# A change to a kernel

A Trainium2 kernel in Tile. Each change is traced through the code before it is run; then its result is given, and at the end why.

## The reference

~~~python
import jax, jax.numpy as jnp
from jax import lax
import numpy as np
D_MODEL = 1024
BATCH = 1
SEQ = 2048
DEPTH = 1
CHUNK = 64
POOL_WIDTH = D_MODEL // 2
POOL_GROUPS = 4
POOL_GROUP_DIM = POOL_WIDTH // POOL_GROUPS
POOL_WINDOWS = (2, 4, 8, 16)
CONV_WIDTH = D_MODEL // 2
CONV_K = 31
D_FF = 4 * D_MODEL
IN_COLS = POOL_WIDTH + 2 * CONV_WIDTH + 2 * D_MODEL
EPS = 1e-6
kernel_name = "hybrid_pool_conformer_conv_gated_block"
def rmsnorm(x, g):
    xf = x.astype(jnp.float32)
    y = xf * lax.rsqrt(jnp.mean(xf * xf, axis=-1, keepdims=True) + EPS)
    return (y * g.astype(jnp.float32)).astype(x.dtype)
def layernorm(x, g, b):
    xf = x.astype(jnp.float32)
    mu = jnp.mean(xf, axis=-1, keepdims=True)
    var = jnp.mean(jnp.square(xf - mu), axis=-1, keepdims=True)
    y = (xf - mu) * lax.rsqrt(var + EPS)
    return (y * g.astype(jnp.float32) + b.astype(jnp.float32)).astype(x.dtype)
def trailing_mean_minus_self(u, window):
    uf = u.astype(jnp.float32)
    c = jnp.cumsum(uf, axis=1)
    c_prev = jnp.pad(c, ((0, 0), (window, 0), (0, 0)))[:, : u.shape[1], :]
    count = jnp.minimum(jnp.arange(1, u.shape[1] + 1, dtype=jnp.float32), float(window))
    mean = (c - c_prev) / count[None, :, None]
    return (mean - uf).astype(u.dtype)
def pool_mixer(u, pool_w, pool_scale, w_pool_out):
    groups = jnp.split(u, POOL_GROUPS, axis=-1)
    pooled = jnp.stack([trailing_mean_minus_self(g, w) for g, w in zip(groups, POOL_WINDOWS)], axis=2)
    mixed = jnp.einsum('bsgc,gcd->bsgd', pooled, pool_w)
    mixed = mixed.reshape(u.shape) * pool_scale
    return mixed @ w_pool_out
def conformer_conv(glu_in, conv_w, conv_b, ln_g, ln_b, w_conv_out):
    a, gate = jnp.split(glu_in, 2, axis=-1)
    v = a * jax.nn.sigmoid(gate)
    rhs = conv_w.astype(v.dtype)[:, None, :]
    v = lax.conv_general_dilated(v, rhs, window_strides=(1,), padding=[(CONV_K - 1, 0)],
                                 dimension_numbers=('NWC', 'WIO', 'NWC'),
                                 feature_group_count=CONV_WIDTH) + conv_b
    v = layernorm(v, ln_g, ln_b)
    v = jax.nn.silu(v)
    return v @ w_conv_out
def setup_inputs(seed: int = 0) -> dict:
    key = jax.random.key(seed)
    ks = jax.random.split(key, 20)
    L, D = DEPTH, D_MODEL
    nrm = lambda k, shape, fan_in: jax.random.normal(k, shape, jnp.float32) * (fan_in ** -0.5)
    gain = lambda k, shape: 1.0 + 0.05 * jax.random.normal(k, shape, jnp.float32)
    return {
        "x": jax.random.normal(ks[0], (BATCH, SEQ, D), jnp.float32),
        "norm_mix_pre": gain(ks[1], (L, D)),
        "w_in": nrm(ks[2], (L, D, IN_COLS), D),
        "pool_w": nrm(ks[3], (L, POOL_GROUPS, POOL_GROUP_DIM, POOL_GROUP_DIM), POOL_GROUP_DIM),
        "pool_scale": gain(ks[4], (L, POOL_WIDTH)),
        "w_pool_out": nrm(ks[5], (L, POOL_WIDTH, D), POOL_WIDTH),
        "conv_w": nrm(ks[6], (L, CONV_K, CONV_WIDTH), CONV_K),
        "conv_b": 0.02 * jax.random.normal(ks[7], (L, CONV_WIDTH), jnp.float32),
        "conv_ln_g": gain(ks[8], (L, CONV_WIDTH)),
        "conv_ln_b": 0.02 * jax.random.normal(ks[9], (L, CONV_WIDTH), jnp.float32),
        "w_conv_out": nrm(ks[10], (L, CONV_WIDTH, D), CONV_WIDTH),
        "w_o": nrm(ks[11], (L, D, D), D),
        "norm_mix_post": gain(ks[12], (L, D)),
        "norm_mlp_pre": gain(ks[13], (L, D)),
        "w_up": nrm(ks[14], (L, D, D_FF), D),
        "w_down": nrm(ks[15], (L, D_FF, D), D_FF),
        "norm_mlp_post": gain(ks[16], (L, D)),
    }
def reference(x, norm_mix_pre, w_in, pool_w, pool_scale, w_pool_out, conv_w, conv_b,
              conv_ln_g, conv_ln_b, w_conv_out, w_o, norm_mix_post, norm_mlp_pre,
              w_up, w_down, norm_mlp_post):
    for l in range(DEPTH):
        h = rmsnorm(x, norm_mix_pre[l])
        proj = h @ w_in[l]
        u_pool, u_glu, g_a, g_b = jnp.split(
            proj, [POOL_WIDTH, POOL_WIDTH + 2 * CONV_WIDTH, POOL_WIDTH + 2 * CONV_WIDTH + D_MODEL], axis=-1)
        branch_a = pool_mixer(u_pool, pool_w[l], pool_scale[l], w_pool_out[l])
        branch_b = conformer_conv(u_glu, conv_w[l], conv_b[l], conv_ln_g[l], conv_ln_b[l], w_conv_out[l])
        merged = jax.nn.sigmoid(g_a) * branch_a + jax.nn.sigmoid(g_b) * branch_b
        x = x + rmsnorm(merged @ w_o[l], norm_mix_post[l])
        h = rmsnorm(x, norm_mlp_pre[l])
        f = jnp.square(jax.nn.relu(h @ w_up[l])) @ w_down[l]
        x = x + rmsnorm(f, norm_mlp_post[l])
    return x
_drawn_inputs = setup_inputs
def setup_inputs(seed=0):
    import zlib
    import numpy as np
    out = dict(_drawn_inputs(seed))
    spreads = {}
    factors = {'conv_b': 3.583, 'conv_ln_b': 6.818}
    for name, (base, spread) in spreads.items():
        noise = np.random.default_rng([zlib.crc32(name.encode()), seed]).standard_normal(out[name].shape)
        drawn = base * np.exp(spread * noise) if base else spread * noise
        out[name] = __import__('jax').numpy.asarray(drawn.astype(out[name].dtype))
    for name, factor in factors.items():
        out[name] = (out[name] * factor).astype(out[name].dtype)
    return out
~~~

## The kernel

This version passes the check below. Parts that the changes do not touch are left out, as marked.

~~~python
from contextlib import ExitStack, contextmanager, nullcontext
import concourse.bass as bass
import concourse.tile as tile
from concourse import mybir
from concourse._compat import with_exitstack
from concourse.masks import make_identity
F32 = mybir.dt.float32
F32R = mybir.dt.float32r
I32 = mybir.dt.int32
AF = mybir.ActivationFunctionType
ALU = mybir.AluOpType
NOSYNC = mybir.DependencyInfo(mybir.DependencyClass.NoSync, mybir.DependencyReason.SCHED_ONLY)
P = 128
D = 1024
SEQ = 2048
T = 512
G = T // P
TB = 1024
NB = SEQ // TB
DC = D // P
CPS = DC // 2
CW = 512
CC = CW // P
TAPS = 31
DFF = 4096
SLABS = DFF // D
WINDOWS = (2, 4, 8, 16)
HALO = 16
EPS = 1e-6
AHEAD = 260
# ... lines 31 to 34 left out
C_PSC = 8
# ... lines 36 to 38 left out
C_POST = 24
C_MPRE = 32
C_MPOST = 40
C_CNT = 48
C_CW = C_CNT + 4 * HALO
NCONST = C_CW + CC * TAPS
# ... lines 45 to 53 stand in the diff
def block_kernel(
    ctx: ExitStack,
    tc: tile.TileContext,
    xt: bass.AP,
    xm: bass.AP,
    w_in: bass.AP,
    w_pool: bass.AP,
    w_po: bass.AP,
# ... lines 62 to 67 left out
):
# ... lines 69 to 71 left out
    PS = dict(space=bass.MemoryType.PSUM)
    p_const = pool("const", 1)
    p_dram = pool("dram", 1, space=bass.MemoryType.DRAM)
    p_sm = pool("psm", 2)
    p_wr = pool("pwr", 4)
# ... lines 77 to 82 left out
    def nm(s):
        seq[0] += 1
        return f"{s}_{seq[0]}"
    def mk(pl, tag, dt=F32, shape=(P, TB)):
        return pl.tile(list(shape), dt, tag=tag, name=nm(tag))
    def dram(tag, shape=(P, TB), dt=F32):
        return p_dram.tile(list(shape), dt, tag=nm(tag), name=nm(tag))
    def two(ap):
        return ap.rearrange("p (c t) -> p c t", c=2)
    def per_token(ap):
        return ap.unsqueeze(1).to_broadcast([P, 2, T])
    def add(o, a, b):
        return nc.vector.tensor_tensor(o, a, b, op=ALU.add)
    def sub(o, a, b):
        return nc.vector.tensor_tensor(o, a, b, op=ALU.subtract)
    def mul(o, a, b):
        return nc.vector.tensor_tensor(o, a, b, op=ALU.mult)
    def load(o, src):
        return nc.sync.dma_start(o, src)
    def aside(o, src):
# ... lines 103 to 108 stand in the diff
        return i
    def ordered(i):
        to = marks.get(mybir.EngineType.PE)
        if to is not None:
            tc.add_manual_dep(i.ins, to.name, NOSYNC, reason="main line")
        return i
    @contextmanager
    def behind():
        traced = nc.cur_bb.bb.instructions
        last, at = traced[-1], dict(marks)
        yield
        start = next(k for k in reversed(range(len(traced))) if traced[k] is last) + 1
        for i in traced[start:]:
            to = at.get(i.engine, at.get(mybir.EngineType.PE))
# ... lines 123 to 129 left out
    nc.gpsimd.memset(inv_d, 1.0 / D)
    inv_c = p_const.tile([P, 1], F32, tag="invc", name="inv_c")
    nc.gpsimd.memset(inv_c, 1.0 / CW)
    vd = [dram("vd", (P, TAPS - 1 + SEQ)) for _ in range(CC)]
    ud = [dram("ud", (P, HALO + SEQ)) for _ in range(CC)]
    def clear_halos():
        zero = mk(p_ws, "ws")[:, : TAPS - 1]
        nc.gpsimd.memset(zero, 0.0)
        for c in range(CC):
            load(vd[c][:, : TAPS - 1], zero)
            load(ud[c][:, :HALO], zero[:, :HALO])
    sad, sbd, mad, x1d = (
        {(b, c, t): dram(tag) for b in range(NB) for c in range(CPS) for t in (0, 1)}
        for tag in ("sad", "sbd", "mad", "x1d")
    )
    yd, zd, mxd = (
        {(b, c, p): dram(tag, dt=dt) for b in range(NB) for c in range(CC) for p in parts}
        for tag, dt, parts in (("yd", F32, (0,)), ("zd", F32, (0,)), ("mxd", F32, (0,)))
    )
    fd, lod = {}, {}
    def col(i):
        return cst[:, i : i + 1]
    def split(src, pl, tag):
        hi = mk(pl, tag, F32R)
        lo = mk(pl, tag, F32R)
        nc.scalar.copy(hi, src)
        sub(lo, src, f32(hi))
        return hi, lo
    def split_w(src, n=TB, low=None):
        hi = mk(p_wh, "wh", F32R)
        lo = mk(p_wl, "wl", F32R)
        nc.scalar.copy(hi[:, :n], src[:, :n])
        if low is None:
            sub(lo[:, :n], src[:, :n], f32(hi[:, :n]))
        else:
            load(f32(lo), low)
        return hi, lo
    ahead = [AHEAD]
    def load_w(src, key):
        with tc.high_priority(offset=ahead[0]):
            raw = mk(p_wr, "wr")
            load(raw, src)
            known = kept.get((key, "low"))
            w = split_w(raw) if known is None else None
            if key is None:
                return w
        if w is None:
            with tc.high_priority(offset=260):
                w = split_w(raw, low=known)
        if known is None:
            kept[key, "low"] = dram("kept")
            later.append((kept[key, "low"], f32(w[1])))
        return w
# ... lines 183 to 192 left out
    def matmuls(ps, w, at, rhs, start=True, stop=True, main=True):
        order = passes(len(rhs))
        for n, (wp, k, xp) in enumerate(order):
            i = nc.tensor.matmul(
                ps,
                w[wp][:, (at + k) * P : (at + k + 1) * P],
                rhs[k][xp],
                start=start and n == 0,
                stop=stop and n == len(order) - 1,
                skip_group_check=True,
            )
            if main and n == 0:
                ordered(i)
        return i
    def psum(lab):
        return ps_mm.tile([P, TB], F32, tag="mm", name=nm(lab))
    def cell_rhs(cells):
        return [
            tuple(part[:, c * T : (c + 1) * T] for part in cell) for cell in cells for c in (0, 1)
        ]
    def product(ps, w, cells, start=True, stop=True):
        rhs = cell_rhs(cells)
        i = [matmuls(ps[:, q * T : (q + 1) * T], w, 4 * q, rhs, start, stop) for q in (0, 1)]
        mark(i[1])
    def weight_parts(src, key, b, keep, raw):
        s = {}
        def get(q):
            if q not in raw:
                raw[q] = mk(p_wr, "wr")
                load(raw[q], src[q])
            return raw[q]
        def minus(a, b, op=sub):
# ... lines 225 to 227 left out
        def source(i):
            if i in (1, 2, 4):
                return get({1: 0, 2: 1, 4: 3}[i])
            if (key, i, "sum") in kept and b:
                if ("s", i) not in raw:
                    raw["s", i] = mk(p_wr, "wr")
                    load(raw["s", i], kept[key, i, "sum"])
                return raw["s", i]
            if i == 7:
                return minus(get(0), get(2))
            if i in (5, 6) and 1 not in s:
                s[1] = minus(get(2), get(3), add)
            if i == 6:
                s[2] = minus(s[1], get(0))
# ... lines 242 to 244 left out
            return minus(get(1), s[2])
        def save(i, what, tile):
            kept[key, i, what] = dram("kept")
            later.append((kept[key, i, what], f32(tile)))
        def part(i):
            with tc.high_priority(offset=ahead[0]):
                for q in {1: (0,), 2: (1,), 4: (3,), 7: (0, 2), 5: (2, 3), 6: (2, 3, 0), 3: (1,)}[i]:
                    if (key, i, "sum") not in kept or not b:
# ... lines 253 to 265 stand in the diff
                if keep == "sums" and i not in (1, 2, 4):
                    save(i, "sum", t)
            return w
        return part
    def token_parts(ops, raw, pl, tag, tmp):
        def minus(a, b):
            o = mk(*tmp)
            sub(o, a, b)
# ... lines 274 to 276 left out
        def both(i, cells):
            ops[i] = []
            for j in J:
                ops[i].append(split(cells(j), pl, tag))
                yield
        t1, t2 = {}, {}
        def first(j):
# ... lines 284 to 290 left out
        yield from both(5, first)
# ... lines 292 to 295 left out
    class Parts:
# ... lines 297 to 301 left out
        def some(self, raw, n):
            self.raw = raw
            for _ in range(n):
                self.step()
        def need(self, i):
            while len(self.ops.get(i, ())) < 2:
                next(self.gen)
            return self.ops[i]
    class Octet:
        def __init__(self, src, u, b, parts, sink, lab, keep=None, raw=None):
            self.parts, self.sink, self.lab = parts, sink, lab
            self.raw = raw or {}
            self.weight = weight_parts(src[u], (lab, u), b, keep, self.raw)
            self.ps = {}
# ... lines 316 to 322 stand in the diff
            if then is not None:
                self.parts.need(then)
            acc = {1: "x", 2: "z", 6: "x", 5: "y", 7: "x", 3: "y", 4: "x"}[i]
            if i in (1, 2, 5):
                self.ps[acc] = psum(self.lab)
            ps = self.ps[acc]
            product(ps, w, cells, start=i in (1, 2, 5), stop=i in (2, 3, 4))
            flush()
            if i == 1:
                self.s1 = self.held(ps)
                if self.s2 is not None:
                    self.sink(0, 0, self.s2, self.s1)
            elif i == 2 and self.s1 is None:
                self.s2 = self.held(ps)
            elif i == 2:
                self.sink(0, 0, ps, self.s1)
            elif i == 6:
                self.s6 = self.held(ps)
            elif i == 5:
                self.s5 = self.held(ps)
            elif i == 7:
                self.sink(1, 1, ps, self.s5)
            elif i == 3:
                self.sink(0, 1, ps, self.s6)
            else:
                self.sink(1, 0, ps, None)
            bg()
    def run_octets(octets, bg):
# ... lines 351 to 357 stand in the diff
        return mk(p_sm, tag, dt, (P, 2 * G))[:, :n]
    def root_acc(st, ss, inv_n, at=0, start=None, stop=True):
        for g in range(G):
            nc.tensor.matmul(
                st[:, at + g : at + g + 1], ss[:, g * P : (g + 1) * P], inv_n,
                start=start is None or (start and g == 0), stop=stop, skip_group_check=True,
            )
    def root_psum():
        return mk(ps_rb, "rb", F32, (P, T))
# ... lines 367 to 417 left out
    def spread_dve(y, tmp):
        yh, yl = small("sp", G, F32R), small("sq", G, F32R)
        nc.vector.tensor_copy(yh, y)
        sub(yl, y, f32(yh))
# ... lines 422 to 424 left out
        for i, part in enumerate((yh, yl)):
            nc.vector.tensor_tensor(
                dg[:, i * T : (i + 1) * T].rearrange("p (g q) -> p g q", g=G),
                f32(ident).unsqueeze(1).to_broadcast([P, G, P]),
                f32(part).unsqueeze(2).to_broadcast([P, G, P]),
# ... lines 430 to 432 left out
    def spread_pe(dg, w=None):
        rb = mk(ps_rb, "rb", F32, (P, T))
        if isinstance(dg, tuple):
# ... lines 436 to 449 left out
        with tc.high_priority(offset=URGENT):
# ... lines 451 to 464 left out
        def add(self, src, scale=1.0):
            sq = mk(*self.tmp)
            nc.scalar.activation(sq, src, AF.Square, scale=scale)
            if self.ss is None:
                self.ss = sq
            else:
                add(self.ss, self.ss, sq)
# ... lines 472 to 483 left out
    BIG, TR = (p_big, "big"), (p_tr, "tr")
    W = HALO + TB
    def tr(dt=F32):
        return mk(*TR, dt)
# ... lines 488 to 497 left out
    def lazily(make):
        kept = {}
        def get(c, t):
            if (c, t) not in kept:
                kept[c, t] = make(c, t)
            return kept[c, t]
# ... lines 504 to 544 left out
        before = traced[-1]
# ... lines 546 to 552 left out
    def first_octet():
        raw, cells = {}, {}
        def raw_cell(c, t):
            hi, lo = mk(*BIG, F32R), mk(*BIG, F32R)
# ... lines 557 to 591 left out
        def gated(t, ps, sg):
            o = scaled(t, ps)
            mul(o, o, sg)
            for i in (0, 1):
                at = TAPS - 1 + t * T
                load(vd[i][:, at : at + T], o[:, i * T : (i + 1) * T])
        LOW = {0: 1, 1: 2, 3: 4}
        with tc.high_priority(offset=URGENT), in_turn():
            load(cst, params)
            for what in ((0, 0), 0, (1, 0), (2, 0), 1, (3, 0), 2, 3) + ORDER_X[CPS:]:
                if isinstance(what, tuple):
                    load_x(0, x0, (what,))
                else:
                    raw[what] = mk(p_wr, "wr")
# ... lines 606 to 618 left out
            for c in range(CPS):
                raw_cell(c, 1)
            sqs = first_squares(1)
            for u, q in ((1, 0), (1, 1), (2, 1), (2, 0)):
                ahead_raw[u - 1][q] = mk(p_wr, "wr")
                load(ahead_raw[u - 1][q], w_in[u, q])
        b00 = block(0, 0)
        with tc.high_priority(offset=URGENT), in_turn():
            first_spread(0, y)
        b10 = block(1, 0)
        with tc.high_priority(offset=URGENT), in_turn():
# ... lines 630 to 634 left out
        with tc.high_priority(offset=URGENT), in_turn():
            first_spread(1, y)
            for _ in range(4):
# ... lines 638 to 640 left out
        with tc.high_priority(offset=URGENT), in_turn():
# ... lines 642 to 645 left out
    def first_parts(ops):
        def make(c, t):
            x = x0[c, t]
            with tc.high_priority(offset=URGENT) if t else nullcontext():
                for i in (0, 1):
                    s = slice(i * T, (i + 1) * T)
                    nc.vector.scalar_tensor_tensor(
                        x[:, s], x[:, s], col(C_PRE + 2 * c + i), r0[t], op0=ALU.mult, op1=ALU.mult
                    )
            return x
        return token_parts(ops, lazily(make), *BIG, TR)
    r_in = {}
    def in_stats(b):
        r = mk(p_ss, "r", F32, (P, W))[:, :TB]
        for t in (0, 1):
            st = yield from token_squares(b, t)
            yield 1
            def got(_, rb):
                nc.scalar.copy(r[:, t * T : (t + 1) * T], rb)
            yield from spread_steps(root_dve(st, mean=1.0 / D), TR, 4, got)
        r_in[b] = r
    def input_parts(b, ops):
        x = load_x(b, {})
        r = r_in[b]
        def make(c, t):
            gained(x[c, t], x[c, t], C_PRE, c)
            mul(two(x[c, t]), two(x[c, t]), per_token(r[:, t * T : (t + 1) * T]))
            return x[c, t]
        yield from token_parts(ops, lazily(make), *BIG, TR)
    def block_out(a, b):
# ... lines 676 to 682 stand in the diff
            sg = {}
            def sink(m, t, ps, s):
                g = block_out(ps, s)
                if m == 0:
                    sg[t] = g if s is not None else tr()
                    mark(nc.scalar.activation(sg[t], g, AF.Sigmoid))
                else:
                    sg[t, 1] = g
                if t in sg and (t, 1) in sg:
                    o = sg[t]
                    mul(o, o, sg[t, 1])
                    for i in (0, 1):
                        at = TAPS - 1 + b * TB + t * T
                        load(vd[2 * u + i][:, at : at + T], o[:, i * T : (i + 1) * T])
            return Octet(w_in, u, b, parts, sink, "glu", "sums", raw[u - 1] if not b else None)
        return [one(u) for u in ((0, 1) if b else (1,))]
    def pool_in(b, parts, raw=None):
        def sink(m, t, ps, s):
            o = block_out(ps, s)
            if o is ps:
                o = tr()
                mark(nc.scalar.copy(o, ps))
            for i in (0, 1):
                at = HALO + b * TB + t * T
                load(ud[2 * m + i][:, at : at + T], o[:, i * T : (i + 1) * T])
        return [Octet(w_in, 2, b, parts, sink, "pool", "sums", raw)]
    def gate(b, parts, at, to, lab, keep):
        def one(u):
            def sink(m, t, ps, s):
                g = block_out(ps, s)
                o = tr() if g is ps else g
                mark(nc.scalar.activation(o, g, AF.Sigmoid))
                store(to[b, u + 2 * m, t], o)
            return Octet(w_in, at + u, b, parts, sink, lab, keep)
        return [one(0), one(1)]
    sums = {}
    def conv_steps(b, groups, ahead=True):
        def get(c):
            v = window(TAPS - 1 + TB)
            load(v, vd[c][:, b * TB : b * TB + TAPS - 1 + TB])
            return v
        v = None
        for c in groups:
            if v is None:
                v = get(c)
                yield 1
            nv = None
            acc = mk(p_y, "y")
            for k in range(TAPS):
                wk = col(C_CW + c * TAPS + k)
                if k == 0:
                    nc.vector.tensor_scalar(
                        acc, v[:, :TB], wk, col(C_CB + c), op0=ALU.mult, op1=ALU.add
                    )
                else:
                    nc.vector.scalar_tensor_tensor(
                        acc, v[:, k : k + TB], wk, acc, op0=ALU.mult, op1=ALU.add
                    )
                if ahead and k == 15 and c != groups[-1]:
                    nv = get(c + 1)
                yield
            v = nv
            if c == 0:
                sums[b] = mk(p_ss, "sm")
                nc.vector.tensor_copy(sums[b], acc)
            else:
                add(sums[b], sums[b], acc)
            load(yd[b, c, 0], acc)
            yield
    def norm_steps(b, lag):
        yield 3
        sh, sl = split(sums[b], *TR)
# ... lines 755 to 757 left out
        def prefetch(c):
            y[c] = tr()
# ... lines 760 to 762 left out
        for t in (0, 1):
            s = slice(t * T, (t + 1) * T)
            rb = mk(ps_rb, "rb", F32, (P, T))
            nc.tensor.matmul(rb, ones, sh[:, s], start=True, stop=False)
            nc.tensor.matmul(rb, ones, sl[:, s], start=False, stop=True)
            nc.scalar.activation(mu[:, s], rb, AF.Copy, scale=1.0 / CW)
        yield 1
        ss = mk(p_ss, "sm")
        for c in range(CC):
            if c + 2 < CC:
                prefetch(c + 2)
            sub(y[c], y[c], mu)
            load(yd[b, c, 0], y[c])
            sq = ss if c == 0 else tr()
# ... lines 777 to 783 left out
        halves = [ss[:, t * T : (t + 1) * T] for t in (0, 1)]
        def got(t, rb):
            nc.scalar.copy(r[:, t * T : (t + 1) * T], rb)
        yield from inv_rms_steps(halves, inv_c, TR, lag, got)
# ... lines 788 to 790 left out
        for c in range(CC + 1):
            if c < CC:
                if c + 1 < CC:
                    prefetch(c + 1)
                mul(y[c], y[c], r)
                sg[c] = tr()
                nc.scalar.activation(
                    sg[c], y[c], AF.Sigmoid, scale=col(C_LG + c), bias=col(C_LB + c)
                )
                nc.scalar.activation(
                    y[c], y[c], AF.Identity, scale=col(C_LG + c), bias=col(C_LB + c)
                )
            if c:
                mul(y[c - 1], y[c - 1], sg[c - 1])
# ... lines 805 to 815 stand in the diff
            load(s, ud[g][:, b * TB : b * TB + W])
            load(u, ud[g][:, HALO + b * TB : HALO + b * TB + TB])
            return s, u
        s, u = get(0)
        yield 1
        for g in range(CC):
            w, m = WINDOWS[g], 1
            while m < w:
                lo = HALO - (w - 2 * m)
                s2 = window(W) if alone or m in (2, 8) else mk(p_ss, "r", F32, (P, W))
                add(s2[:, lo:], s[:, lo:], s[:, lo - m : W - m])
                s, m = s2, 2 * m
                yield
            if b == 0:
                mul(
                    s[:, HALO : HALO + w],
                    s[:, HALO : HALO + w],
                    cst[:, C_CNT + g * HALO : C_CNT + g * HALO + w],
                )
# ... lines 835 to 853 stand in the diff
        return hi, lo
    def parted(hi, lo):
        nc.scalar.copy(hi, f32(lo))
        sub(lo, f32(lo), f32(hi))
        return hi, lo
    def fetch(d, b):
        with tc.high_priority(offset=60):
            cells = [cell_of(d[b, c, 0], (BIG, BIG)) for c in range(CC)]
            return [parted(*c) for c in cells]
    def fetch_spread(d, b):
        homes = [BIG] * CC + [(p_ws, "ws")] * 2 + [TR] * 2
        cells = [cell_of(d[b, c, 0], (homes[c], homes[CC + c])) for c in range(CC)]
        return [parted(*c) for c in cells]
    def half(cells, t):
        return [tuple(p[:, t * T : (t + 1) * T] for p in hl) for hl in cells]
    def ahead_by_one(keys, fetch_one, n=1):
        coming = []
        for i, k in enumerate(keys):
            while len(coming) <= n and i + len(coming) < len(keys):
                coming.append(fetch_one(keys[i + len(coming)]))
            yield k, coming.pop(0)
    def branch_a(b, mixed, bg):
        def gate_of(k):
            sg = tr()
            load(sg, sad[(b, *k)])
            return sg
# ... lines 880 to 886 stand in the diff
            mark(i)
            flush()
            with tc.high_priority(offset=URGENT):
                mark(mul(sg, ps, sg))
            load(mad[b, c, t], sg)
            bg()
    def merge(b, bg, made=none):
        z = fetch(zd, b)
        merged = {}
        def gate_of(k):
            sg, ma = tr(), tr()
            with tc.high_priority(offset=100) if b else nullcontext():
# ... lines 899 to 901 left out
        keys = [(c, t) for c in range(CPS) for t in (0, 1)]
        for (c, t), (sg, ma) in ahead_by_one(keys, gate_of, 1 + b):
            if t == 0:
                w = load_w(w_co[c], ("co", c))
            ps = psum("B")
            for q in (0, 1):
                i = matmuls(ps[:, q * T : (q + 1) * T], w, CC * q, half(z, t))
            mark(i)
            flush()
            mark(mul(sg, ps, sg))
            if b:
                merged[c, t] = mk(*BIG)
                add(merged[c, t], sg, ma)
                made(merged, {(1, 1): 2, (2, 0): 1, (2, 1): 1, (3, 0): 1}.get((c, t), 0))
            else:
                add(sg, sg, ma)
                merged[c, t] = split(sg, *BIG)
            bg()
        return merged
    q2 = {}
    def out_proj(b, merged, halves, bg, made, early=none):
# ... lines 923 to 930 left out
        raw = lazily(make)
        for ts in halves:
            sq = {t: Squares(TR) for t in ts}
            for c in range(CPS):
                ws = [load_w(w_o[c % 2, 2 * (c // 2) + i], ("wo", c, i)) for i in (0, 1)]
                for t in ts:
                    ps = psum("wo")
                    for i in (0, 1):
                        for k in (0, 1):
                            i_mm = matmuls(
                                ps[:, i * T : (i + 1) * T], ws[k], 4 * i,
# ... lines 942 to 944 left out
                    mark(i_mm)
# ... lines 946 to 949 left out
                    bg()
# ... lines 951 to 956 left out
            for t in ts:
                for c in range(CPS):
                    x[c, t] = mk(*BIG)
                    aside(x[c, t], xt[b, c, t])
            def roots(ts=ts, sq=sq):
                def got(k, rb):
                    rbs[ts[k]] = rb
                with tc.high_priority(offset=URGENT):
# ... lines 965 to 975 left out
    def merged_parts(ops, cells):
        raw = lambda c, t: cells[c, t]
# ... lines 978 to 982 left out
        def part(i, j, x):
# ... lines 984 to 1010 left out
    def out_weights(u):
        src, s = w_o[u], {}
        def get(q):
            t = mk(p_wr, "wr")
            load(t, src[q])
            return t
# ... lines 1017 to 1033 left out
        def part(i):
# ... lines 1035 to 1038 left out
    def out_proj_2(b, cells, made):
# ... lines 1040 to 1042 left out
        ps, held = {}, {}
# ... lines 1044 to 1049 left out
        raw = lazily(make)
# ... lines 1051 to 1061 left out
        def fetch_x(t):
            for c in range(CPS):
                x[c, t] = mk(*BIG)
                load(x[c, t], xt[b, c, t])
        def roots(t):
            def got(_, rb):
                rbs[t] = rb
            with tc.high_priority(offset=URGENT):
# ... lines 1070 to 1076 left out
        for n, (u, i) in enumerate(WO):
# ... lines 1078 to 1080 left out
            if i in (1, 2, 5):
                ps[k] = psum("wo")
# ... lines 1083 to 1087 left out
            elif i == 2:
                sink(u, 0, p, held[u, 1])
            elif i == 4:
                sink(u + 2, 0, p, None)
            elif i == 5:
                sink(u + 2, 1, p, held[u, 7])
            else:
                sink(u, 1, p, held[u, 6])
# ... lines 1096 to 1103 left out
            with behind():
                for _ in range(STEPS.get((u, i), 0)):
# ... lines 1106 to 1109 left out
    def mlp_scale(b, buf):
        st = None
        for t in (0, 1):
            sq = Squares(buf)
            for c in range(0, CPS, 2):
                x = [mk(*buf) for _ in (0, 1)]
# ... lines 1116 to 1132 left out
        yield
    def mlp_up(b, parts):
        def one(u):
            f = {}
            late = (b and u >= 2) or u >= 4
# ... lines 1138 to 1144 stand in the diff
                f[m, t] = o
                def keep(i, cell, how=load):
                    fd[b, u, i] = dram("fd")
                    how(fd[b, u, i], cell)
                if (m, t) != (0, 1) or not late:
                    keep((m, t), o, store)
                if len(f) == 3 and (1, 0) not in f:
                    d = tr()
                    sub(d, f[1, 1], f[0, 1])
                    keep("t3", d)
                    if late:
                        sub(f[0, 1], f[0, 1], f[0, 0])
                        keep("t1", f[0, 1])
                    if late:
                        e = f["e"] = tr()
                        add(e, d, f[0, 0])
                        keep("t2", e)
                if late and (m, t) == (1, 0):
                    h = tr()
                    sub(h, o, f["e"])
                    keep("t4", h)
            return Octet(w_up, u, b, parts, sink, "up", "sums" if u < 2 else None)
        return [one(u) for u in range(2 * SLABS)]
    def chain_of(*gens):
        for g in gens:
            yield from g
    class Lane:
        def __init__(self, rate, *gens):
            self.rate, self.gens, self.credit, self.wait = rate, list(gens), 0, 0
        def __call__(self):
            if self.wait:
                self.wait -= 1
                return
            self.credit += self.rate
            while self.credit >= 1 and self.gens:
                self.credit -= 1
                n = next(self.gens[0], 0)
                if n == 0:
                    self.gens.pop(0)
                    self.credit += 1
                elif n:
                    self.wait, self.credit = n - 1, 0
        def empty(self):
            with behind():
                for g in self.gens:
                    drain(g)
            self.gens = []
    lanes = []
    def bg():
        with behind():
            for lane in lanes:
                lane()
    def drain(gen):
        for _ in gen:
            pass
    def empty():
        for lane in lanes:
            lane.empty()
        lanes.clear()
    def run(*octets):
        run_octets([o for group in octets for o in group], bg)
    parts = Parts(first_parts)
# ... lines 1207 to 1213 stand in the diff
        def run(i, *a):
            was(i, *a)
            if i == at:
                f()
        o.run = run
        return o
    def after_glu():
# ... lines 1221 to 1234 stand in the diff
    stats.empty()
    rest = tail.gens
    mixed = fetch(mxd, 0)
    parts = Parts(lambda ops: input_parts(1, ops))
    lanes.clear()
    branch_a(0, mixed, parts.step)
    done = set()
    def marked(gen, k):
        yield from gen
        done.add(k)
    def behind_all(gen, *ks):
        while not done.issuperset(ks):
# ... lines 1247 to 1257 stand in the diff
        [then(pooling, pi)],
        g1[0],
        g1[1],
        gate(1, parts, 5, sbd, "gb", "sums"),
# ... lines 1262 to 1272 stand in the diff
    )
    lanes.clear()
    mixed = fetched
    n = [0]
    def step():
        n[0] += 1
        if n[0] <= 3:
            with behind():
                next(chain, None)
        else:
# ... lines 1283 to 1295 stand in the diff
    p_fo = pool("pfo", 5)
    def fo(dt=F32):
        return mk(p_fo, "fo", dt)
    acc = {}
    LAST = SLABS - 1
    DOWN = (5, 6, 1, 3, 7, 4, 2)
    DOWN_LAST = (1, 6, 5, 3, 7, 4, 2)
    wsum, lows = {}, {}
    def last_weights():
        def fetch_one(k):
# ... lines 1306 to 1308 left out
            if i in (5, 7):
                got.append(fo())
# ... lines 1311 to 1314 left out
        for (o, i), got in ahead_by_one(keys, fetch_one):
# ... lines 1316 to 1319 left out
            if i == 7:
                sub(t, t, got[1])
            if i == 6:
                sub(t, s, t)
            if i == 3:
                sub(t, t, s)
            if i in (5, 6, 3, 7):
                wsum[i, o] = dram("wsum")
# ... lines 1328 to 1330 left out
            hi, lo = split(t, *TR)
            yield 1
            lows[i, o] = dram("lows")
            load(lows[i, o], f32(lo))
# ... lines 1335 to 1337 left out
    def weights_down(s):
        raw = lambda o, q: w_down[2 * s + o, q]
        held = {}
        def get(o, q):
            t = mk(p_wr, "wr")
            load(t, raw(o, q))
            return t
        def source(i, o):
            if i == 5:
                t = held[o] = mk(p_ws, "ws")
                add(t, get(o, 2), get(o, 3))
                return t
            if i == 6:
                t = held[o]
                sub(t, t, get(o, 0))
                return t
            if i == 3:
                t = held[o]
                sub(t, get(o, 1), t)
                return t
            if i == 7:
                t = mk(p_ws, "ws")
                sub(t, get(o, 0), get(o, 2))
                return t
            return get(o, {1: 0, 2: 1, 4: 3}[i])
        def part(i, o):
            with tc.high_priority(offset=AHEAD):
                if s < LAST:
                    return split_w(source(i, o))
                if (i, o) in wsum:
                    t = mk(p_wr, "wr")
# ... lines 1369 to 1371 left out
                hi, lo = mk(p_wh, "wh", F32R), mk(p_wl, "wl", F32R)
                nc.scalar.copy(hi, t)
# ... lines 1374 to 1376 left out
    def token_cells(s, i, b, home=TR, hi_home=None):
# ... lines 1378 to 1390 left out
        with tc.high_priority(offset=AHEAD):
            cells = []
            homes = [hi_home or (p_fo, "fo"), hi_home or (BIG if s == LAST else (p_fo, "fo"))]
            for j in (0, 1):
                u = 2 * s + j
                lo = mk(*home, F32R)
# ... lines 1397 to 1409 left out
                hi = mk(*homes[j], F32R)
# ... lines 1411 to 1461 left out
    class Finish:
# ... lines 1463 to 1543 left out
        def at_end(self):
            with tc.high_priority(offset=URGENT):
# ... lines 1546 to 1550 left out
                for i in (0, 1):
                    h = slice(i * T, (i + 1) * T)
                    nc.scalar.activation(sq[:, h], y[:, h], AF.Square, scale=SQ)
                    at = len(nc.cur_bb.bb.instructions)
# ... lines 1555 to 1586 left out
    FIRST = (1,)
    jobs = [(s, i, b) for s in range(LAST) for i in DOWN for b in range(NB)]
    jobs = [job for job in jobs if job not in [(0, i, 0) for i in FIRST]]
# ... lines 1590 to 1609 left out
        for _ in range(n):
# ... lines 1611 to 1614 left out
    lanes += [Lane(1, chain)]
    filler(weights_down(0))
    octs = mlp_up(1, parts)
    then(lambda: lanes.extend([Lane(1, scales()), Lane(1, last_weights())]), octs[1])
    got = []
    for n, i in enumerate((5, 7, 3)):
        then(lambda n=n: got.append(token_cells(*jobs[n], BIG, BIG if n == 2 else None)), octs[-1], i)
    run(octs)
    empty()
    part = {}
    coming = got
    for n, (s, i, b) in enumerate(jobs):
        if s < LAST and i == DOWN[0] and b == 0:
            part = weights_down(s)
        if s == LAST and i == DOWN_LAST[0]:
            part = weights_down(s)
            if b == 0:
                lanes += [Lane(2, fin[0, 1].steps(2), fin[0, 0].steps(2))]
            else:
                lanes += [Lane(2, fin[1, 1].steps(1)), Lane(2, fin[1, 0].first_squares())]
        if s == LAST or b == 0 or (s, i) in [(0, i) for i in FIRST]:
            w = [part(i, o) for o in (0, 1)]
# ... lines 1637 to 1641 left out
        while len(coming) < (2 if s == LAST else 1) and n + 1 + len(coming) < len(jobs):
            job = jobs[n + 1 + len(coming)]
            coming.append(token_cells(*job, BIG if n < 4 else TR))
        down_product(s, i, b, w, cells)
        if s == LAST - 1 and i == 1:
            lanes.append(Lane(1, recombine(b, ((2, 1), (1, 6), (7, 1), (1, 5), (3, 1)))))
        if s == LAST - 1 and i == 7:
            lanes.append(Lane(1, recombine(b, ((4, 7), (5, 7)))))
        if (s, i, b) == (LAST - 1, DOWN[-1], 1):
            empty()
    fin[1, 0].at_end()
    empty()
def kernel(**inputs):
# ... lines 1655 to 1658 left out
    def tiles(w):
        k, m = w.shape
        return w.reshape(k // P, P, m // P, P).transpose(2, 1, 0, 3)
    def pairs(w):
        return tiles(w).reshape(4, 2, P, 4, P).transpose(0, 2, 1, 3, 4)
    def cols(w):
        return w.reshape(-1, P).T
    def octets(w, which):
# ... lines 1667 to 1671 left out
        return np.stack([np.stack(q) for q in o]).transpose(0, 1, 3, 2, 4, 5).reshape(-1, 4, P, D)
# ... lines 1673 to 1675 left out
    params = np.concatenate(
        [
# ... lines 1678 to 1685 left out
            np.broadcast_to(counts.reshape(1, -1), (P, 4 * HALO)),
            g["conv_w"].reshape(TAPS, CC, P).transpose(2, 1, 0).reshape(P, CC * TAPS),
        ],
        axis=1,
    )
    up_octs = [(4 * s + e, 4 * s + 2 + e) for s in range(SLABS) for e in (0, 1)]
    arrays = {
# ... lines 1693 to 1700 stand in the diff
        "w_down": np.concatenate([octets(w, ((0, 2), (1, 3))) for w in g["w_down"].reshape(4, D, D)]),
        "params": params,
    }
    arrays = {k: np.ascontiguousarray(a) for k, a in arrays.items()}
    nc = bacc.Bacc("TRN2", target_bir_lowering=False, num_devices=1, dynamic_dma_scratch_size=1024)
    args = [nc.dram_tensor(k, a.shape, F32, kind="ExternalInput").ap() for k, a in arrays.items()]
    args.append(nc.dram_tensor("out", (NB, CPS, 2, P, TB), F32, kind="ExternalOutput").ap())
# ... lines 1708 to 1710 left out
    y = np.asarray(r.results[0]["out"]).reshape(NB, CPS, 2, P, 2, T)
    return y.transpose(0, 2, 5, 1, 4, 3).reshape(1, SEQ, D)
~~~

## The check

Each version is built for the chip and then run in the instruction-level simulator with its race detector on. The run must end, and the outputs must be finite and agree with the reference within bounds. A version can fail by a data race, a semaphore race, a deadlock, NaN or inf, wrong values, a read of memory that it has not written, or a refusal by the build. The simulator fills memory that was never written with NaN and refuses most reads of bytes that still belong to an earlier tile. Tile gives a tile its slot at its first write; tiles of one tag take their slots in the order in which the code first writes them, while other ready work may be reordered; a deadlock over slots is found when the kernel is built.

## Change 1, to the kernel above

~~~diff
--- before.py
+++ after.py
@@ -45,9 +45,10 @@
 GLU, POOL, GA, GB = (((4, 2), (5, 3)), ((0, 1),), ((6, 8), (7, 9)), ((10, 12), (11, 13)))
 IN_OCTS = GLU + POOL + GA + GB
 START = ((0, 1), (0, 2), (1, 2), (1, 1), (0, 5), (0, 6), (0, 3), (0, 7))
-START += ((1, 5), (0, 4), (1, 6), (1, 3), (1, 7), (1, 4))
+START += ((1, 6), (0, 4), (1, 5), (1, 7), (1, 3), (1, 4))
 ORDER = (1, 2, 6, 5, 7, 3, 4)
 IDLE = (28, 7, 9)
+KN = dict(fr=0.5, fy=4, fs=24, held=0, out=100, up=0, pw=100, pl=80, tail0=1.3, tail1=3, first=1, at=0, b1=2.8, b1b=2.8, pool1=1.7, conv1=2.0, c_b=0, c_wo=6, c_up=0.9, c_up2=2.8, up_at=0, lagn=1, lag0=1, ahead=260, look=2, statn=1, stat_at=5, more_at=4)
 def f32(ap):
     return ap.bitcast(F32)
 @with_exitstack
@@ -103,6 +104,8 @@
         return nc.gpsimd.dma_start(o, src)
     def store(o, src):
         return nc.scalar.dma_start(o, src)
+    def urgent(k):
+        return tc.high_priority(offset=KN[k]) if KN[k] else nullcontext()
     marks = {}
     def mark(i):
         marks[i.ins.engine] = i.ins
@@ -253,13 +256,13 @@
                         get(q)
                 if (key, i, "sum") in kept and b:
                     source(i)
-            with tc.high_priority(offset=40):
+            with tc.high_priority(offset=KN['pw']):
                 t = source(i)
                 w = raw.pop(("w", i), None)
                 if w is None and not ((key, i, "low") in kept and b):
                     w = split_w(t)
             if (key, i, "low") in kept and b:
-                with tc.high_priority(offset=80):
+                with tc.high_priority(offset=KN['pl']):
                     w = split_w(t, low=kept[key, i, "low"])
             if keep and not b:
                 save(i, "low", w[1])
@@ -316,7 +319,8 @@
             self.s1 = self.s2 = None
         def held(self, ps):
             s = tr()
-            mark(nc.scalar.copy(s, ps))
+            with urgent("held"):
+                mark(nc.scalar.copy(s, ps))
             return s
         def run(self, i, then, bg):
             w, cells = self.weight(i), self.parts.need(i)
@@ -351,7 +355,7 @@
         jobs = [(octets[k], i) for k, i in START]
         jobs += [(o, i) for o in octets[2:] for i in ORDER]
         for n, (o, i) in enumerate(jobs):
-            o.run(i, jobs[min(n + (2 if n > 3 else 1), len(jobs) - 1)][1], bg)
+            o.run(i, jobs[min(n + (KN['look'] if n > 3 else 1), len(jobs) - 1)][1], bg)
             if n == 3:
                 o.raw.clear()
     def small(tag, n, dt=F32):
@@ -676,7 +680,8 @@
         if b is None:
             return a
         o = tr()
-        mark(add(o, a, b))
+        with urgent("out"):
+            mark(add(o, a, b))
         return o
     def glu(b, parts, raw=(None, None)):
         def one(u):
@@ -805,11 +810,37 @@
                 load(zd[b, c - 1, 0], y[c - 1])
             yield 1
     pw = [p_const.tile([P, CW], F32R, tag=f"pw{i}", name=f"pw{i}") for i in (0, 1)]
-    def pool_weight():
-        raw = mk(p_wr, "wr")[:, :CW]
-        load(raw, w_pool)
-        nc.scalar.copy(pw[0], raw)
-        sub(pw[1], raw, f32(pw[0]))
+    w_pp = [dram("wpp", (P, D)) for _ in range(CPS)]
+    def pool_weights():
+        yield KN['fs']
+        raw = tr()
+        load(raw[:, :CW], w_pool)
+        for g in range(CC):
+            part = raw[:, g * P : (g + 1) * P]
+            nc.scalar.activation(part, part, AF.Copy, scale=col(C_PSC + g))
+        nc.scalar.copy(pw[0], raw[:, :CW])
+        sub(pw[1], raw[:, :CW], f32(pw[0]))
+        yield
+        def get(g):
+            t = mk(*TR, F32R)
+            load(f32(t), w_po[g])
+            return t
+        for g, t in ahead_by_one(range(CC), get):
+            hi, lo = mk(*TR, F32R), t
+            nc.scalar.copy(hi, f32(t))
+            sub(lo, f32(t), f32(hi))
+            yield KN['fy']
+            ps = psum("mix")
+            for h in (0, 1):
+                n = slice(h * T, (h + 1) * T)
+                matmuls(ps[:, n], pw, g, [(hi[:, n], lo[:, n])], main=False)
+            w = tr()
+            nc.scalar.copy(w, ps)
+            yield
+            for c in range(CPS):
+                load(w_pp[c].rearrange("p (q k m) -> p q k m", q=2, k=CC)[:, :, g],
+                     w[:, 2 * c * P : 2 * (c + 1) * P].rearrange("p (q m) -> p q m", q=2))
+            yield
     def pool_steps(b, alone):
         def get(g):
             s, u = window(W), tr()
@@ -835,19 +866,13 @@
             nc.vector.scalar_tensor_tensor(
                 u, s[:, HALO:], 1.0 / w, u, op0=ALU.mult, op1=ALU.subtract
             )
-            hl = split(u, *TR)
             if g + 1 < CC:
-                s, u = get(g + 1)
-            yield 3
-            ps = psum("mix")
-            for t in (0, 1):
-                h = slice(t * T, (t + 1) * T)
-                matmuls(ps[:, h], pw, g, [tuple(p[:, h] for p in hl)], main=False)
-            o = tr()
-            nc.scalar.activation(o, ps, AF.Copy, scale=col(C_PSC + g))
+                s, n = get(g + 1)
             yield
-            load(mxd[b, g, 0], o)
-            yield
+            load(mxd[b, g, 0], u)
+            if g + 1 < CC:
+                u = n
+            yield 1
     def cell_of(d, homes):
         hi, lo = (mk(*home, F32R) for home in homes)
         load(f32(lo), d)
@@ -880,7 +905,7 @@
         keys = [(c, t) for c in range(CPS) for t in (0, 1)]
         for (c, t), sg in ahead_by_one(keys, gate_of, 2):
             if t == 0:
-                w = load_w(w_po[c], ("po", c))
+                w = load_w(w_pp[c], ("po", c))
             ps = psum("A")
             for q in (0, 1):
                 i = matmuls(ps[:, q * T : (q + 1) * T], w, CC * q, half(mixed, t))
@@ -1138,7 +1163,8 @@
             def sink(m, t, ps, s):
                 o = tr()
                 if s is not None:
-                    mark(add(o, ps, s))
+                    with urgent("up"):
+                        mark(add(o, ps, s))
                     ps = o
                 mark(nc.scalar.activation(o, ps, AF.Relu))
                 nc.scalar.activation(o, o, AF.Square)
@@ -1207,7 +1233,8 @@
     first_octet()
     parts.need(6)
     o2, = glu(0, parts, ahead_raw[:1])
-    tail = Lane(1.9, conv_steps(0, (0,)))
+    NF = KN['first']
+    tail = Lane(KN['tail0'], conv_steps(0, tuple(range(NF))))
     stats = Lane(1, in_stats(1))
     def then(f, o, at=4):
         was = o.run
@@ -1221,14 +1248,18 @@
         ahead[0] = AHEAD
         lanes.append(tail)
     def more():
-        pool_weight()
-        tail.gens.append(chain_of(pool_steps(0, True), conv_steps(0, (1, 2, 3), False)))
-        tail.rate = 3
+        ahead[0] = AHEAD
+        lanes.append(Lane(KN['fr'], pool_weights()))
+        tail.gens.append(chain_of(pool_steps(0, True), conv_steps(0, tuple(range(NF, 4)), False)))
+        tail.rate = KN['tail1']
     pi = pool_in(0, parts, ahead_raw[1])[0]
     ahead[0] = 45
+    if not KN['at']:
+        lanes.append(tail)
+    then(lambda: lanes.append(stats), o2, KN['stat_at'])
     run(
-        [then(lambda: (after_glu(), lanes.append(stats)), o2)],
-        [then(more, pi)],
+        [then(after_glu, o2, KN['at']) if KN['at'] else o2],
+        [then(more, pi, KN['more_at'])],
         gate(0, parts, 3, sad, "ga", "lows"),
         gate(0, parts, 5, sbd, "gb", "sums"),
     )
@@ -1247,11 +1278,11 @@
             yield 1
         yield from gen
     rest = [marked(chain_of(*rest), "conv")]
-    lanes += [Lane(3.2, *rest, marked(norm_steps(0, 1), "norm"))]
+    lanes += [Lane(KN['b1'], *rest, marked(norm_steps(0, KN['lag0']), "norm"))]
     def pooling():
-        lanes[0].rate = 3.2
-        lanes.append(Lane(1.7, marked(pool_steps(1, False), "pool")))
-        lanes.append(Lane(2.0, behind_all(conv_steps(1, (0, 1, 2, 3)), "conv", "pool")))
+        lanes[0].rate = KN['b1b']
+        lanes.append(Lane(KN['pool1'], marked(pool_steps(1, False), "pool")))
+        lanes.append(Lane(KN['conv1'], behind_all(conv_steps(1, (0, 1, 2, 3)), "conv", "pool")))
     pi = pool_in(1, parts)[0]
     g1 = glu(1, parts), gate(1, parts, 3, sad, "ga", "lows")
     run(
@@ -1262,11 +1293,11 @@
     )
     conv1 = lanes.pop()
     empty()
-    conv1.rate = 0.5
+    conv1.rate = KN['c_b']
     lanes.append(conv1)
     merged = merge(0, bg)
     fetched = []
-    conv1.rate = 6
+    conv1.rate = KN['c_wo']
     parts = Parts(lambda ops: token_parts(ops, lambda c, t: parts.raw(c, t), *BIG, TR))
     chain = out_proj(
         0, merged, ((0,), (1,)), bg, parts.some, lambda: fetched.extend(fetch_spread(mxd, 1))
@@ -1283,13 +1314,13 @@
             parts.step()
     parts.need(2)
     branch_a(1, mixed, step)
-    conv1.rate = 1.2
-    conv1.gens.append(norm_steps(1, 2))
+    conv1.rate = KN['c_up']
+    conv1.gens.append(norm_steps(1, KN['lagn']))
     lanes.append(conv1)
     def faster():
-        conv1.rate = 2.8
+        conv1.rate = KN['c_up2']
     octs = mlp_up(0, parts)
-    then(faster, octs[1])
+    then(faster, octs[KN['up_at']])
     run(octs)
     empty()
     early.close()
@@ -1693,8 +1724,8 @@
         "xt": g["x"].reshape(NB, 2, T, CPS, 2, P).transpose(0, 3, 1, 5, 4, 2).reshape(NB, CPS, 2, P, TB),
         "xm": g["x"].reshape(NB, 2, G, P, D),
         "w_in": octets(g["w_in"], IN_OCTS),
-        "w_pool": g["pool_w"].transpose(1, 0, 2).reshape(P, CW),
-        "w_po": pairs(g["w_pool_out"]).reshape(4, P, D),
+        "w_pool": g["pool_w"].transpose(2, 0, 1).reshape(P, CW),
+        "w_po": g["w_pool_out"].reshape(4, P, D),
         "w_co": pairs(g["w_conv_out"]).reshape(4, P, D),
         "w_o": octets(g["w_o"], ((0, 2), (1, 3))),
         "w_up": octets(g["w_up"], up_octs),
~~~

### Trace

1. The hunks, in order:
- `START`: octet 1 now runs 6,(0,4),5,7,3,4. A table `KN` is added.
- `urgent(k)`: a priority wrapper, used in `held`, `block_out` and the up sink.
- `part`: priority offsets become 100 and 80.
- `run_octets`: look-ahead becomes `KN['look']`, 2.
- `pool_weight` is replaced by the generator `pool_weights`. It touches `pw`, new DRAM tiles `w_pp`, tag "tr" and PSUM tag "mm".
- `pool_steps` no longer multiplies by `pw`; it stores `u` into `mxd`.
- `branch_a` reads `w_pp[c]` instead of `w_po[c]`.
- Lanes: new rates and triggers, and a lane `Lane(KN['fr'], pool_weights())`.
- Host: `w_pool` transposed (2,0,1); `w_po` a plain reshape.

2. Does the new `START` order break the octet's sums? Octet 1 runs 2,1,6,5,7,3,4. Product 1 opens "x" and 6 adds to it, with `s6` held. Product 5 opens "y", with `s5` held. Product 7 adds to x and sinks with `s5`; 3 adds to y and sinks with `s6`; 4 closes x. Each held tile is made before its sink, and only 1, 2 and 5 start a group. After its first two products this is `ORDER`. It closes on the `acc` map.

3. Can the four "wr" slots run short at (1,6)? At n == 3 `o.raw.clear()` drops octet 1's raw tiles. At (1,6) `get` loads its q = 2, 3, 0. Octet 0 still owns q = 3 for (0,4); its q1 ended at (0,3), and q0 and q2 at (0,7). Three plus one is four, and `pool = pool("pwr", 4)` in effect gives four: `p_wr = pool("pwr", 4)`. Then (0,4) frees one. (1,3) needs q1 after that. It fits exactly.

4. Is the folded weight right? The reference needs W'[g·128+c, n] = Σ_d pool_w[g,c,d]·scale[g·128+d]·w_po[g·128+d, n].
- `transpose(2, 0, 1).reshape(P, CW)` puts d on partitions and g·128+c in columns.
- `scale=col(C_PSC + g)` scales each partition d.
- The matmul contracts over d, with `pw` block g as the stationary operand. The Trainium skill's TensorE page gives a matmul as lhsT.T @ rhs, so `ps` holds c by n.
- Each half is 512 fp32 columns, one bank.

The algebra agrees.

5. Does the store layout agree with the reader? `"p (q k m) -> p q k m"` with `[:, :, g]` writes column q·512 + g·128 + m of `w_pp[c]` from n = (2c+q)·128 + m. `branch_a` reads `(CC*q + k)*P`, the same column for k = g. The old `pairs(...)` layout was [c, p, q, k, m], the same. The source and destination are both [128, 2, 128]. This closes.

6. Is each operand legal? `lo = t` is overwritten by `sub(lo, f32(t), f32(hi))` element by element, as `parted` does. PSUM is read by ScalarE through `nc.scalar.copy(w, ps)`. The DMA source `w` is in SBUF. Nothing illegal is seen.

7. Who writes `w_pp` before `branch_a(0, ...)` reads it? Only `pool_weights`, and only when its lane is stepped. The lane is appended in `more`, by `then(more, pi, KN['more_at'])` with more_at = 4. `then` calls `was(i, *a)` first, so `more` runs after that job's own `bg()`. For octet 1, product 4 is the last of the 14 `START` jobs, n = 13. The remaining jobs are `octets[2:]`: two `gate` calls of two octets each, 4 × 7 = 28. `Octet.run` calls `bg()` once, so the lane is called 28 times.

8. Stepping that lane by hand, with rate 0.5:
- Call 1: credit 0.5.
- Call 2: credit 1, `next` returns `KN['fs']` = 24, so `wait` = 23 and credit = 0.
- Calls 3 to 25: `if self.wait` returns, 23 times.
- Call 26: credit 0.5.
- Call 27: credit 1. The generator loads `raw`, scales it, makes `pw` and yields None.
- Call 28: credit 0.5.

No call remains. The group loop, with its `yield KN['fy']`, matmuls and the loads into `w_pp`, has not been entered.

9. Is the lane drained afterwards? The lines after the run are `stats.empty()`, `rest = tail.gens`, `mixed = fetch(mxd, 0)`, `parts = Parts(...)`, `lanes.clear()`. `stats.empty()` drains only the stats lane. `rest` takes only the tail's generators; the weight generator was put in its own `Lane`, not in `tail.gens`. `lanes.clear()` drops it without `empty()`. The global `empty()`, which would drain every lane, runs only much later and sees a list without it.

10. Could a first-phase lane call be missed, so that the generator finishes after all? Even four further groups would need more than four steps each, with waits of 4 after every `KN['fy']`. That is far beyond any off-by-one in 28.

11. The next statement is `branch_a(0, mixed, parts.step)`. At t == 0 it does `w = load_w(w_pp[c], ("po", c))`, whose `load(raw, src)` reads all of `w_pp[0]`. No instruction has ever written that DRAM tile, and no dependency can order the read behind a write that was never traced. The old code read the kernel input `w_po[c]`, which was always filled.

12. Remaining places. `mxd[0, g]`: the tail at rate 3 gives up to 84 credits. Its pool chain has one opening yield and, per group, 1 to 4 window yields plus two more, so `u` is stored before `fetch(mxd, 0)` unless conv remains long; the conv of group 0 started at the run's beginning. The variable hand-over `s, n = get(g + 1)` then `u = n` keeps the old `u` for its store. The "tr" count is in left-out lines, so no slot total is formed.

13. Weighing. The layout, the octet order and the "wr" slots hold. The read of `w_pp` is certain on every schedule, because the writing instructions are not emitted. The forecast is a read of memory never written, met at the first `load_w(w_pp[c], ...)`; a NaN in the product would be the same fault seen later.

Verdict before the run: it reads memory that it has not written, or goes out of bounds (chance of passing: 5 in 100).

### Result

The version produced NaN or inf.

~~~text
NonfiniteError: wpp_195_208 has 131072 nan elements, 100%
~~~

## Trying a fix

Steps 7 to 11 found this fault. The 131072 nan elements, 100%, reported for `wpp_195_208` are a whole 128 by 1024 `w_pp` tile. The repair must finish `pool_weights` before `branch_a(0, ...)`; draining its lane after the run does so for any `KN` rate or wait.

~~~diff
--- before.py
+++ after.py
@@ -1250,7 +1250,8 @@
     def more():
         ahead[0] = AHEAD
-        lanes.append(Lane(KN['fr'], pool_weights()))
+        lanes.append(folding)
         tail.gens.append(chain_of(pool_steps(0, True), conv_steps(0, tuple(range(NF, 4)), False)))
         tail.rate = KN['tail1']
+    folding = Lane(KN['fr'], pool_weights())
     pi = pool_in(0, parts, ahead_raw[1])[0]
     ahead[0] = 45
@@ -1265,4 +1266,5 @@
     )
     stats.empty()
+    folding.empty()
     rest = tail.gens
     mixed = fetch(mxd, 0)
~~~

The drain emits all four groups and their stores into every `w_pp` tile before the first `load_w(w_pp[c], ...)`, so the reads gain a producer. The weight tiles now take "tr" and "mm" slots after the gate octets have closed their sums. Each group holds about four "tr" tiles, with a slot total that is not printed. The fold's algebra and layout agree with the reader, so slots or an unseen later fault are the main risk. Chance of passing: 77 in 100.

The patched version was refused by the build.

~~~text
DOES NOT COMPILE: [INTERNAL_ERROR] [NCC_INLA001] Unhandled exception with message: === BIR verification failed ===
Reason: Instruction output is consumed by FP32r matmult I-2517 but is not rounded to FP32r
Instruction: I-2509
Opcode: DMACopy
Instruction Source: (DMACopy: I-2509)Source Kernel "kernel:"File "kernel.py",line 102
Output index: 0
Argument AP:
Access Pattern: [[1024,128],[1,1024]]
Offset: 0
Memory Location: {tr_698_2508}@SB<0,175744>(128x4096)#Internal DebugInfo: <tr_698_2508||[128, 1024]>
[cut]
~~~

### A second try, on top of the first

The first patch emits the fold, as it had to, but the build stopped before any run, so the NaN is untested; a fault that the dropped generator hid now shows. The cut message says that DMACopy I-2509, at line 102, the DMA in `load`, fills the 128 by 1024 tile `tr_698_2508`, which FP32r matmult I-2517 consumes. That fits `get(g)` in `pool_weights`: `load(f32(t), w_po[g])` puts raw fp32 into an `F32R` tile, then `hi, lo = mk(*TR, F32R), t` makes that tile the matmul operand. The later `sub` rounds it, yet the verifier counts the DMA as a producer. `cell_of` with `parted` looks alike but loads an internal DRAM tile; that the kernel input makes the difference is likely, not shown. The raw weight needs its own F32 tile, with `split` writing fresh operands.

~~~diff
--- before.py
+++ after.py
@@ -823,11 +823,9 @@
         yield
         def get(g):
-            t = mk(*TR, F32R)
-            load(f32(t), w_po[g])
+            t = tr()
+            load(t, w_po[g])
             return t
         for g, t in ahead_by_one(range(CC), get):
-            hi, lo = mk(*TR, F32R), t
-            nc.scalar.copy(hi, f32(t))
-            sub(lo, f32(t), f32(hi))
+            hi, lo = split(t, *TR)
             yield KN['fy']
             ps = psum("mix")
~~~

Now only the ScalarE copy and the VectorE subtraction write the fold's matmul operands, both with `F32R` outputs, so the refusal should go. The DMA touches an F32 tile that no matmul reads. One more "tr" tile is allocated per group, but `t` ends at the subtraction, before `w` is written, so about four stay live. The unseen slot total and the still untested values remain the risk; the fold's order and layout agree. Chance of passing: 80 in 100.

The patched version passed the check.

The pass confirms that draining the lane gives every `w_pp` tile its writer and that the build accepts the `split` operands; nothing was run on a chip. Both faults are cured. The drain still emits all four groups after the 28 calls, so the change's spreading by `fr` and `fy` among the gate octets is given up; a higher `fr` alone cannot restore it. The `yield KN['fs']` costs 23 skipped calls, and the first `yield KN['fy']` then takes the last three of the 28, so no group's matmuls would be emitted. A smaller `fs` is needed, and with `fs` = 1 at the present `fr` only the groups stored at calls 13 and 22 fit. With `fs` = 1 and `fr` = 1 all four fit, the last at call 26. The first try's "for any `KN` rate or wait" is too wide: a `yield` of 0 makes `Lane` drop the generator as finished, and `folding.empty()` then has nothing left to drain. It holds for waits of at least 1. That a kernel input makes the verifier differ stays a guess.

## Why change 1 failed

A generator emits nothing until it is stepped, and after `lanes.clear()` a lane's generators emit nothing more unless something else still holds and steps them, as `rest = tail.gens` does for the tail. Nothing held the lane of `pool_weights`. Stepped on at rate 0.5, the lane would store its first group at call 36 and its last at call 63, against 28 calls. Before the change `w_po`, a kernel input, needed no writer.

The second rule is the build's: it asks that what an FP32r matmul consumes be rounded to FP32r. It refused the `w_po` DMA of raw fp32 as a producer of such an operand, although a rounding instruction overwrites the tile before the matmul. How far the refusal reaches is not shown: `cell_of` with `parted` loads fp32 from `mxd` in the same form and passes. Separate tiles written by `split` satisfy it. Before the change `pool_steps` made its operands with `split`, and the old `pool_weight` loaded into an fp32 tile.

A chip would be harmed by the first fault: the program lacks the writes, so the branch would multiply leftover DRAM bytes. The second is refused before a chip is reached.

The trace in hindsight. The forecast was right: an unwritten `w_pp`, reported as NaN. Steps 8 and 9 decided it, and the count of 28 calls and the discard by `lanes.clear()` recompute correctly.

Step 6 is false in "Nothing illegal is seen": once the fold was emitted, the build refused its raw DMA into the `F32R` tile. The likeness to `parted` did not carry over, and the first run could not show it, because those lines were never traced.

Step 10 is false in "more than four steps each": each group has three yields, `KN['fy']` and two plain ones. "waits of 4" is false too: `self.wait, self.credit = n - 1, 0` gives 3 skipped calls. A group takes 9 calls at rate 0.5, so its conclusion holds.

Step 3 first quotes `pool = pool("pwr", 4)`; the code has `p_wr = pool("pwr", 4)`, which it gives next.

The patched version keeps `START`, the host transposes, the `w_pp` layout and all of `KN`, so its pass bears out the conclusions of steps 2 to 5 and settles the `mxd` doubt of step 12 in the simulator and its "tr" doubt at the build.

To carry over. When a change moves the producer of a buffer into a generator stepped by a rate-limited lane, count the lane's remaining calls against its credits and waits, and check that something drains it before its list is cleared and the buffer is read. Code that was never emitted was never checked by the build, so read its operands again once it is.
